# A change to a kernel

A Trainium2 kernel in Tile. Each change is traced through the code before it is run; then its result is given, and at the end why.

## The inputs

From the reference program:

~~~python
D_MODEL = 1024
BATCH = 1
SEQ = 256
DEPTH = 1
N_MEM = 256
HEAD_DIM = 64
FOX_HEADS = D_MODEL // HEAD_DIM
FOX_W = FOX_HEADS * HEAD_DIM
SB_HEADS = D_MODEL // HEAD_DIM
SB_W = SB_HEADS * HEAD_DIM
LRU_W = D_MODEL
LRU_BLOCKS = D_MODEL // HEAD_DIM
LRU_BW = LRU_W // LRU_BLOCKS
LRU_CONV = 4
LRU_C = 8.0
MEM_HEADS = 4
MEM_HD = D_MODEL // MEM_HEADS
MEM_W = MEM_HEADS * MEM_HD
N_BRANCH = 4
BRANCH_W = D_MODEL
D_FF = ((8 * D_MODEL // 3 + 255) // 256) * 256
FFN_CONV = 3
Q_BLOCK = 128
EPS = 1e-6
N_IN = 3 * FOX_W + FOX_HEADS + 2 * LRU_W + 3 * SB_W + MEM_W + N_BRANCH * D_MODEL
DEPTH_2 = 2
GRID_W = 64
CTX_LEN = 256
BRANCH_W_2 = 512
NA_HEADS = 8
NA_DH = BRANCH_W_2 // NA_HEADS
NA_WIN_R = 8
NA_WIN_C = 16
DA_HEADS = 4
DA_DH = 64
DA_VD = 2 * DA_DH
DA_QK = DA_HEADS * 2 * DA_DH
GM_GROUPS = 4
GM_CHUNK = 128
GM_GW = BRANCH_W_2 // GM_GROUPS
N_BRANCH_2 = 3
N_EXPERTS = 16
EC_CAPACITY = 2
EXPERT_FF = 1024
ROPE_THETA = 10000.0
ROPE_AXIS = DA_DH // 2
N_MOD = 6
def setup_inputs(seed=0):
    out = dict(first_inputs(seed))
    for name, value in second_inputs(seed + 1).items():
        if name != "x":
            out[name + "_2"] = value
    return out
def setup_inputs(seed=0):
    import zlib
    import numpy as np
    out = dict(_drawn_inputs(seed))
    spreads = {}
    factors = {'attn_norm_g': 5.416,
     'mem_norm_g': 8.0,
     'fox_q_norm_g': 8.0,
     'fox_k_norm_g': 8.0,
     'lru_conv_b': 4.619,
     'lru_b_a': 21.411,
     'lru_b_x': 8.0,
     'mem_q_norm_g': 8.0,
     'mem_k_norm_g': 8.0,
     'b_gate': 8.0,
     'ffn_norm_g': 4.198,
     'ffn_conv_b': 8.0,
     'g_norm1_2': 3.32,
     'g_norm2_2': 4.277,
     'na_rpb_2': 25.742,
     'da_lam_q1_2': 7.172,
     'da_lam_k1_2': 8.0,
     'da_lam_q2_2': 5.335,
     'da_lam_k2_2': 43.196,
     'da_subln_g_2': 25.078,
     'gm_ln_g_2': 5.86,
     'gm_ln_b_2': 8.0,
     'gm_b_s_2': 3.535}
    for name, (base, spread) in spreads.items():
        noise = np.random.default_rng([zlib.crc32(name.encode()), seed]).standard_normal(out[name].shape)
        drawn = base * np.exp(spread * noise) if base else spread * noise
        out[name] = jnp.asarray(drawn.astype(out[name].dtype))
    for name, factor in factors.items():
        out[name] = (out[name] * factor).astype(out[name].dtype)
    return out
~~~

## The kernel

This version passes the check below. Parts that the changes do not touch are left out, as marked.

~~~python
import math
from contextlib import ExitStack
import numpy as np
import concourse.bass as bass
import concourse.tile as tile
from concourse import mybir
F32 = mybir.dt.float32
F32R = mybir.dt.float32r
BF16 = mybir.dt.bfloat16
I32 = mybir.dt.int32
AF = mybir.ActivationFunctionType
ALU = mybir.AluOpType
AX = mybir.AxisListType.X
PSUM = bass.MemoryType.PSUM
D = 1024
S = 256
KD = 8
# ... lines 18 to 25 left out
NE = 16
# ... lines 27 to 32 left out
def _pp_layout():
    o = 0
    for name, n in (
# ... lines 36 to 38 left out
        ("b_ada", 96), ("g1", 16), ("g2", 16), ("subln", 2), ("lamq", 8), ("g_final", 8), ("cc", 16),
# ... lines 40 to 45 left out
def _cc_layout():
    o = 0
    for name, n in (("ident", 128), ("perm", 128), ("ropec", 256), ("ropes", 256),
                    ("namask", 64), ("iota", 32), ("sidx", 1), ("bones", 2)):
# ... lines 50 to 53 left out
PLAN = {"start": 2, "every": 6, "ffn": 5, "L0": 5, "moe": 12, "L1": 8}
class K:
    def __init__(self, tc, a, dbg=None):
        self.tc, self.nc, self.a = tc, tc.nc, a
        self.dbg = dbg or {}
    def dump(self, name, src, view=None):
        if name in self.dbg:
            d = self.dbg[name]
            self.nc.sync.dma_start(d if view is None else view(d), src)
    def act(self, out, in_, func=AF.Copy, **k):
        return self.nc.scalar.activation(out, in_, func, **k)
    def tt(self, out, a, b, op, eng=None):
        return (eng or self.nc.vector).tensor_tensor(out=out, in0=a, in1=b, op=op)
    def ts(self, out, a, s1, s2, op0, op1=None, eng=None):
        e = eng or self.nc.vector
# ... lines 69 to 76 stand in the diff
        self.act(h, src)
        self.tt(l, src, h.bitcast(F32), ALU.subtract, eng)
    def parts(self, src, c0, n, KT):
        nc = self.nc
        for k0 in range(0, KT, 8):
            kk = min(8, KT - k0)
            w = self.ring.tile([128, 2048], F32, tag="w", name="w")[:, :kk * n]
            nc.sync.dma_start(w.rearrange("p (k n) -> p k n", k=kk),
                              src[k0 * 128:(k0 + kk) * 128, c0:c0 + n].rearrange("(k p) c -> p k c", p=128))
            self.pump()
            for k1 in range(0, kk, 4):
                k2 = min(4, kk - k1)
                f = slice(0, k2 * n)
                wh = self.spl.tile([128, 1024], F32R, tag="wh", name="wh")
                wl = self.spl.tile([128, 1024], F32R, tag="wl", name="wl")
# ... lines 92 to 94 left out
        return self.ps.tile([128, 512], F32, tag="mm", name="mm", bufs=3)
    def fm(self, src, c0, n, xh, xl, T, use, KT=KD):
# ... lines 97 to 114 left out
    def tm(self, src, c0, n, xh, xl, T, use, KT=KD):
# ... lines 116 to 151 left out
    def pipe(units, first, second, third, before=None):
        st = {}
        n = len(units)
        before = before or (lambda u: None)
# ... lines 156 to 186 left out
    def gtile(self, n=512, dt=F32):
        return self.gp.tile([128, 512], dt, tag="g", name="g")[:, :n]
    def rsqrt(self, ss, n, scale, eps):
        p = self.small
        x = p.tile([128, n], F32, tag="rs_x", name="rs_x", bufs=2)
        self.ts(x, ss, scale, eps, ALU.mult, ALU.add)
        y = p.tile([128, n], F32, tag="rs_y", name="rs_y", bufs=2)
        self.ts(y.bitcast(I32), x.bitcast(I32), -0.5, float(0x5F1FFFF9), ALU.mult, ALU.add)
        t = p.tile([128, n], F32, tag="rs_t", name="rs_t", bufs=2)
        self.tt(t, y, y, ALU.mult)
        self.stt(t, t, -0.703952253, x, ALU.mult, ALU.mult)
        self.stt(y, t, 0.703952253 * 2.38924456, y, ALU.add, ALU.mult)
        self.tt(t, y, y, ALU.mult)
        self.tt(x, t, x, ALU.mult)
        self.ts(t, x, 0.375, -1.25, ALU.mult, ALU.add)
        self.tt(t, t, x, ALU.mult)
        self.stt(y, t, 1.875, y, ALU.add, ALU.mult)
        return y
    def square(self, acc, x, k):
        if k == 0:
            self.act(acc, x[:, 0], AF.Square)
        else:
            sq = self.sqp.tile([128, 256], F32, tag="sq", name="sq") if self.sqp else self.gtile(256)
            self.act(sq, x[:, k], AF.Square)
            self.tt(acc, acc, sq, ALU.add)
    def rms_tok(self, xs, accs=None, idle=False):
        n = 2 * len(xs)
        st = self.ps.tile([128, 512], F32, tag="pv", name="pv", bufs=1)
        if not (accs or idle):
            accs = [self.gtile(256) for _ in xs]
            for acc, x in zip(accs, xs):
                for k in range(KD):
                    self.square(acc, x, k)
        for i, x in enumerate(xs):
            for k in range(1 if accs else KD):
                if accs:
                    sq = accs[i]
                else:
                    sq = self.gtile(256)
                    self.act(sq, x[:, k], AF.Square)
                for t in range(2):
                    self.mm(st[:, 2 * i + t:2 * i + t + 1], sq[:, t * 128:(t + 1) * 128], self.ones,
                            i + k + t == 0, t == 1 and i == len(xs) - 1 and (k == KD - 1 or accs is not None))
        return self.rsqrt(st[:, :n], n, 1.0 / D, EPS)
    def rms_bc(self, xs, accs=None, idle=False):
        y = self.rms_tok(xs, accs, idle)
        n = 2 * len(xs)
# ... lines 234 to 244 left out
    def norm_split(self, x, g, xh, xl, accs=None, idle=False):
        bc = self.rms_bc([x], accs, idle)
        for k in range(KD):
            h = self.gtile(256)
            self.stt(h, x[:, k], g[:, k:k + 1], bc, ALU.mult, ALU.mult)
            self.act(xh[:, k], h)
            self.tt(xl[:, k], h, xh[:, k].bitcast(F32), ALU.subtract, (self.nc.vector, self.nc.gpsimd)[k % 2])
    def mod_split(self, xs, halves, A, sh, xh, xl, accs=None, idle=False):
        bc = self.bc or self.rms_bc(xs, accs, idle)
        self.bc = None
        for k in range(KD):
            for j, (i, x) in enumerate(zip(halves, xs)):
                t = slice(i * 256, (i + 1) * 256)
                h = self.gtile(256)
                self.stt(h, x[:, k], A[:, k, i:i + 1], bc[:, j * 256:(j + 1) * 256], ALU.mult, ALU.mult)
                self.act(xh[:, k, t], h, AF.Identity, bias=sh[:, k, i:i + 1])
                if k % 2:
                    self.act(h, h, AF.Identity, bias=sh[:, k, i:i + 1])
                    self.tt(xl[:, k, t], h, xh[:, k, t].bitcast(F32), ALU.subtract, self.nc.gpsimd)
                else:
                    self.stt(xl[:, k, t], h, sh[:, k, i:i + 1], xh[:, k, t].bitcast(F32), ALU.add, ALU.subtract)
    def softmax(self, s, n, P, scaled=True):
        sm = self.small
        nm = sm.tile([128, 1], F32, tag="nm", name="nm", bufs=4)
        self.nc.vector.tensor_reduce(out=nm, in_=s[:, :n], op=ALU.max, axis=AX, negate=True)
        su = sm.tile([128, 1], F32, tag="su", name="su", bufs=4)
        self.act(P[:, :n], s[:, :n], AF.Exp, bias=nm, accum_out=su)
        r = sm.tile([128, 1], F32, tag="r", name="r", bufs=4)
        self.nc.vector.reciprocal(r, su)
        if scaled:
            self.ts(P[:, :n], P[:, :n], r, None, ALU.mult)
        return r
    def gsplit(self, x):
        n = x.shape[1]
        h, l = self.gtile(n, F32R), self.gtile(n, F32R)
# ... lines 280 to 290 left out
    def run(self):
        nc, tc, a = self.nc, self.tc, self.a
        with ExitStack() as st:
# ... lines 294 to 296 left out
            self.small = pool("small", 1)
# ... lines 298 to 317 left out
    def setup(self):
# ... lines 319 to 333 left out
        self.sidx = c("sidx", 1)
# ... lines 335 to 349 left out
    def block1(self):
        nc, tc, a = self.nc, self.tc, self.a
        X = self.X
        with ExitStack() as st:
# ... lines 354 to 357 left out
            self.tmp = pool("b1tmp", 2)
# ... lines 359 to 362 left out
            self.hl = per.tile([128, KD, 256], F32R, name="hl")
            self.mix = per.tile([128, KD, 256], F32, name="mix")
            self.norm_split(X, self.P("attn_g", 8), self.hh, self.hl, idle=True)
# ... lines 366 to 369 left out
            self.ts(self.bgh, self.P("b_gate", 32), 0.5, None, ALU.mult)
# ... lines 371 to 378 left out
            def use(m, ps):
                self.stt(X[:, m], ps, 0.5, X[:, m], ALU.mult, ALU.add)
            self.squares(self.fm(a["w_out"], 0, D, mh, ml, 256, use), X)
# ... lines 382 to 396 left out
    def merge1(self, n):
        a = self.a
        yh, yl = self.o[n]
        first = n == 1
        ths = {}
        for half in range(4):
            def use_g(m, ps, half=half):
                mm = half * 2 + m
                th = self.tmp.tile([128, 256], F32, tag="th", name="th", bufs=4)
# ... lines 406 to 408 left out
            def use_b(m, ps, half=half):
                mm = half * 2 + m
                if first:
                    self.stt(self.mix[:, mm], ths[mm], 1.0, ps, ALU.add, ALU.mult)
                else:
                    t = self.tmp.tile([128, 256], F32, tag="mt", name="mt")
                    self.stt(t, ths[mm], 1.0, ps, ALU.add, ALU.mult)
                    self.tt(self.mix[:, mm], self.mix[:, mm], t, ALU.add)
                if n == 3:
                    self.split(self.mh[:, mm], self.ml[:, mm], self.mix[:, mm])
            yield from self.fm(a["w_in"], C_GT + n * D + half * 256, 256, self.hh, self.hl, 256, use_g)
            yield from self.fm(a["w_branch"][n], half * 256, 256, yh, yl, 256, use_b)
# ... lines 421 to 426 left out
    def fox_qk(self, name, c0, g):
        raw = self.a8().rearrange("p (c t f) -> p c t f", c=4, t=2)
        ss = self.small.tile([128, 4, 2, 4], F32, tag="fss", name="fss", bufs=2)
        def use(c, t, ps):
            self.act(raw[:, c // 256], ps)
            sq = self.gtile()
# ... lines 433 to 435 left out
        yield from self.tm(self.a["w_in"], c0, D, self.hh, self.hl, 256, use)
        self.pend.append(self.fox_norm(name, raw, ss, g))
    def fox_norm(self, name, raw, ss, g):
# ... lines 439 to 443 left out
        for c in range(5):
# ... lines 445 to 452 left out
            if c < 4:
                n = self.gtile().rearrange("p (t h f) -> p t h f", t=2, h=4)
                rv = raw[:, c].rearrange("p t (h f) -> p (t h) f", h=4)
                yv = y[:, c].rearrange("p t h -> p (t h)").unsqueeze(2).to_broadcast([128, 8, 64])
                self.tt(n.rearrange("p t h f -> p (t h) f"), rv, yv, ALU.mult)
                last = n, c
            yield
    def log1p_exp_neg(self, e, n):
        t, r, s, s2, q = (self.small.tile([128, 32], F32, tag=f"lp{i}", name=f"lp{i}")[:, :n] for i in range(5))
        self.ts(t, e, 2.0, None, ALU.add)
        self.nc.vector.reciprocal(r, t)
        self.tt(s, e, r, ALU.mult)
        self.tt(s2, s, s, ALU.mult)
        self.ts(q, s2, 1.0 / 19, None, ALU.mult)
        for c in (17, 15, 13, 11, 9, 7, 5, 3):
            self.stt(q, q, 1.0 / c, s2, ALU.add, ALU.mult)
        self.ts(s, s, 2.0, None, ALU.mult)
        self.stt(q, q, 1.0, s, ALU.add, ALU.mult)
        return q
    def forget(self):
# ... lines 473 to 479 left out
        ps = self.bank()[:, :256]
        for k in range(KD):
            self.mm(ps, wh[:, k], self.hh[:, k], k == 0, False)
            self.mm(ps, wh[:, k], self.hl[:, k], False, False)
            self.mm(ps, wl[:, k], self.hh[:, k], False, k == KD - 1)
        b = self.P("b_forget", 1)[0:16]
        z16, one = self.gtile(256)[0:16], self.gtile(256)[0:16]
# ... lines 487 to 491 left out
        z, e = (self.small.tile([128, 32], F32, name=f"fg{i}") for i in range(2))
# ... lines 493 to 496 left out
        self.stt(z, z, 0.0, L, ALU.min, ALU.subtract)
# ... lines 498 to 500 left out
        cum, c1 = self.gtile(256)[0:16], self.gtile(256)[0:16]
# ... lines 502 to 506 left out
        for i in range(3):
            pi, ni = pos[32 * i:32 * i + 16], neg[32 * i:32 * i + 16]
            nc.vector.tensor_copy(pi, cum)
            self.ts(ni, pi, -1.0, None, ALU.mult)
            if i < 2:
                nc.vector.tensor_copy(c1, pi)
                self.tt(cum, cum, c1, ALU.subtract)
        self.o["forget"] = pos, neg
        yield
    def y_pair(self, yh, yl, k, pv, scale=1.0):
        if isinstance(scale, float) and scale == 1.0:
            self.act(yh[:, k], pv)
            self.tt(yl[:, k], pv, yh[:, k].bitcast(F32), ALU.subtract)
        else:
            self.act(yh[:, k], pv, AF.Copy if isinstance(scale, float) else AF.Identity, scale=scale)
            self.stt(yl[:, k], pv, scale, yh[:, k].bitcast(F32), ALU.mult, ALU.subtract)
    def fox_proj(self):
        gq = self.small.tile([128, 1], F32, name="gq")
        self.ts(gq, self.P("fox_qg", 1), 0.125, None, ALU.mult)
        yield from self.fox_qk("fq", C_FQ, gq)
        yield from self.fox_qk("fk", C_FK, self.P("fox_kg", 1))
        yield from self.v_tm("fv", C_FV, D, self.hh, self.hl)
    def pv_pair(self, pv, v, hp, pts):
        for i, cs in ((0, slice(0, 256)), (1, slice(128, 256))):
            for j in range(2):
                vh = slice((2 * hp + j) * 64, (2 * hp + j) * 64 + 64)
                self.mm(pv[64 * j:64 * j + 64, cs], v[:, i, vh], pts[j][:, 256 * i:256 * i + (cs.stop - cs.start)],
                        i == 0, i == 1)
    def fox_attn(self):
# ... lines 536 to 538 left out
        yh, yl = o[0] = self.yt(F32R), self.yt(F32R)
        def scores(hp):
            Ps = []
            ss = self.pair()
            for j, s in enumerate(ss):
                r = slice(64 * j, 64 * j + 64)
                self.mm(s[:, 0:128], q[r, hp, 0:128], k[r, hp, 0:128], True, False)
            for j, s in enumerate(ss):
                r = slice(64 * j, 64 * j + 64)
                self.mm(s[:, 128:384], q[r, hp, 128:256], k[r, hp], False, False)
            for j, s in enumerate(ss):
# ... lines 550 to 557 left out
                P = self.gtile(384)
                self.softmax(s, 128, P)
                self.softmax(s[:, 128:], 256, P[:, 128:])
                Ps.append(P)
            return Ps
        def out(hp, pts):
            pv = self.ps.tile([128, 512], F32, tag="pv", name="pv", bufs=1)[:, :256]
            self.pv_pair(pv, v, hp, pts)
            self.y_pair(yh, yl, hp, pv)
        yield from self.pipe(range(8), scores, lambda hp, Ps: self.turn(Ps, 3), out)
    def turn(self, Ps, n):
        pts = []
        for P in Ps:
# ... lines 571 to 573 left out
            pt = self.gtile(n * 128)
            self.nc.vector.tensor_copy(pt, tp[:, :n * 128])
            pts.append(pt)
# ... lines 577 to 580 left out
    def sb_proj(self):
# ... lines 582 to 584 left out
        yield from self.fm(a["w_in"], C_SQ, D, self.hh, self.hl, 256,
                lambda m, ps: self.act(q[:, m], ps, AF.Copy, scale=0.125))
        yield from self.fm(a["w_in"], C_SK, D, self.hh, self.hl, 256, lambda m, ps: self.act(k[:, m], ps))
        self.o["s"] = q, k
        yield from self.v_tm("sv", C_SV, D, self.hh, self.hl)
    def sb_attn(self):
        nc, o = self.nc, self.o
        (q, k), v = o["s"], o["sv"]
        yh, yl = o[2] = self.yt(F32R), self.yt(F32R)
# ... lines 594 to 627 left out
    def gelu2(self, out, x, eng=None):
# ... lines 629 to 640 left out
    def lru_proj(self):
        nc, a = self.nc, self.a
        W = 259
# ... lines 644 to 656 left out
    def lru(self):
# ... lines 658 to 668 left out
        sm = self.small
# ... lines 670 to 674 left out
        sp = sm.tile([128, 8], F32, name="sp")
# ... lines 676 to 708 left out
        yh, yl = self.o[1] = self.yt(F32R), self.yt(F32R)
# ... lines 710 to 757 left out
    def mem_attn(self):
# ... lines 759 to 761 left out
        yh, yl = o[3] = self.yt(F32R), self.yt(F32R)
# ... lines 763 to 793 left out
    def ffn(self, per, tmp):
        nc, a, X = self.nc, self.a, self.X
        self.tmp = tmp
        hh = per.tile([128, KD, 256], F32R, name="fhh")
        hl = per.tile([128, KD, 256], F32R, name="fhl")
# ... lines 799 to 803 left out
        W = 258
# ... lines 805 to 835 left out
    def mods(self):
        nc, a, g = self.nc, self.a, self.glob
        sm = self.small
# ... lines 839 to 860 left out
    def mod_cols(self, i, j, sb):
        nc, sm = self.nc, self.small
# ... lines 863 to 869 left out
        self.tt(self.mod[i][:, 2 * j:2 * j + 2], t, bb.unsqueeze(2).to_broadcast([128, 2, 2]), ALU.add)
# ... lines 871 to 876 left out
    def factor(self, i, c, nm, g, o):
        t = c[nm] = self.small.tile([128, 8, 2], F32, name=f"{nm}{i}")
        gv = self.P(g, 16)[:, i * 8:i * 8 + 8]
        for m in range(2):
            self.stt(t[:, :, m], self.mod[i][:, o:o + 8, m], 1.0, gv, ALU.add, ALU.mult)
    def consts2(self, i, c):
        mod = self.mod[i]
        self.factor(i, c, "A2", "g2", 32)
        gt = self.small.tile([128, 8, 2], F32, name=f"gt1h{i}")
        self.ts(gt, mod[:, 16:24], 0.5, None, ALU.mult)
        c["gt1h"], c["gt2"], c["sh2"] = gt, mod[:, 40:48], mod[:, 24:32]
    def consts1(self, i, c):
        sm = self.small
        self.factor(i, c, "A1", "g1", 8)
        c["sh1"] = self.mod[i][:, 0:8]
        lq = self.P("lamq", 8)[0:64, 4 * i:4 * i + 4]
        pr = sm.tile([64, 2], F32, name=f"lpr{i}")
        self.tt(pr, lq[:, 0:2], lq[:, 2:4], ALU.mult)
        ps = self.ps.tile([128, 512], F32, tag="pv", name="pv", bufs=1)
        self.mm(ps[:, 0:2], self.ones[0:64].to_broadcast([64, 128]), pr)
        le = sm.tile([128, 2], F32, name=f"le{i}")
        self.act(le, ps[:, 0:2], AF.Exp)
        lam = sm.tile([128, 1], F32, name=f"lamv{i}")
        li = 0.8 - 0.6 * math.exp(-0.3 * i)
        self.ts(lam, le[:, 0:1], li, None, ALU.add)
        self.tt(lam, lam, le[:, 1:2], ALU.subtract)
        c["lam"] = lam
        sg = sm.tile([128, 1], F32, name=f"sg{i}")
        self.ts(sg, self.P("subln", 2)[:, i:i + 1], 1.0 - li, None, ALU.mult)
        c["sg"] = sg
    def layer(self, i):
# ... lines 908 to 910 left out
        self.T = T = 256 if last else 512
        mst = ExitStack()
        with ExitStack() as st:
# ... lines 914 to 934 left out
            self.tmp = pool("ltmp", 2, mid)
# ... lines 936 to 941 left out
            self.hh, self.hl = self.hh2, self.hl2
            if i == 0:
                self.mod_split([X], [0], c["A1"], c["sh1"], self.hh, self.hl, self.accs)
                self.fill_in(PLAN["L0"])
            else:
                self.mod_split([X], [0], c["A1"], c["sh1"], self.hh, self.hl, idle=True)
# ... lines 948 to 968 left out
            def use(m, ps):
                self.stt(X[:, m], ps[:, 0:256], c["gt1h"][:, m, 0:1], X[:, m], ALU.mult, ALU.add)
                if not last:
                    self.stt(self.XC[:, m], ps[:, 256:512], c["gt1h"][:, m, 1:2], self.XC[:, m], ALU.mult, ALU.add)
# ... lines 973 to 978 left out
            for done in self.fm(a["w_out_2"][i], 0, D, Two(mh), Two(ml), T, use):
# ... lines 980 to 995 left out
    def fmt(self, name, src, c0, T, scale=1.0):
        out = self.o[name] = self.slot(name).rearrange("p (k t) -> p k t", k=4)
        yield from self.fm(src, c0, 512, self.hh, self.hl, T, lambda m, ps: self.act(out[:, m], ps, AF.Copy, scale=scale))
    def tmt(self, name, src, c0):
        names = [name] if name in self.slots else [name + "0", name + "1"]
        ts = [self.slot(nm).rearrange("p (t f) -> p t f", f=512) for nm in names]
        n = 4 // len(ts)
        self.o[name] = lambda t: ts[t // n][:, t % n]
        yield from self.tm(src, c0, 512, self.hh, self.hl, 512,
                           lambda c, t, ps: self.act(ts[t // n][:, t % n:t % n + 2, c:c + 256], ps))
    def y4(self, n):
        return [self.slot(f"y{n}{p}", F32R).rearrange("p (k t) -> p k t", k=4) for p in "hl"]
    def na_proj(self, w):
        T = self.T
# ... lines 1010 to 1014 left out
        yield from self.fm(w, 2048, 512, self.hh, self.hl, T, use_q)
        if self.i:
            self.mod_split([self.XC], [1], self.c["A1"], self.c["sh1"], self.hh, self.hl)
        yield from self.fmt("nk", w, 0, 512)
        yield from self.tmt("nv", w, 512)
    def na_attn(self):
        nc, a, i, T, o = self.nc, self.a, self.i, self.T, self.o
        q, k, v = o["nq"], o["nk"], o["nv"]
        yh, yl = o[0] = self.y4(0)
        rp = a["na_rpb"][i]
        bias = {}
        def load(hp):
            bias[hp] = []
            for j in range(2):
                h = 2 * hp + j
                bt = self.gtile(384).rearrange("p (j c) -> p j c", j=6)
# ... lines 1031 to 1034 left out
                self.tt(bt, bt, self.namask[:, None, :].to_broadcast([128, 6, 64]), ALU.add, nc.gpsimd)
                bias[hp].append(bt)
        def scores(u):
# ... lines 1038 to 1041 left out
            qs = slice(half * 256 + qb * 128, half * 256 + qb * 128 + 128)
# ... lines 1043 to 1046 left out
            ks = slice(0, 512) if half == 0 else slice(256, 512)
            rows = [slice(64 * j, 64 * j + 64) for j in range(2)]
            self.mm3_pair([s[:, :nk * 128] for s in ss], [(at(qp, r, qs), at(kp, r, ks)) for r in rows])
            for j, s in enumerate(ss):
                if half == 0:
                    b = bias[hp][j][:, 2 - 2 * qb:6 - 2 * qb].rearrange("p j c -> p (j c)")
                    self.tt(s[:, 0:256], s[:, 0:256], b, ALU.add)
                P = self.gtile(nk * 128)
                self.softmax(s, nk * 128, P)
                Ps.append(P)
# ... lines 1057 to 1063 left out
        def out(u, pts):
# ... lines 1065 to 1069 left out
            for t in range(nk):
                for j in range(2):
                    vh = slice((2 * hp + j) * 64, (2 * hp + j) * 64 + 64)
# ... lines 1073 to 1076 left out
            hs = slice(half * 256, half * 256 + 256)
            if half:
                self.y_pair(yh[:, :, hs], yl[:, :, hs], hp, pv[0])
            else:
                sp = lambda t: t.rearrange("p k (r c) -> p k r c", c=64)
                self.y_pair(sp(yh[:, :, hs]), sp(yl[:, :, hs]), hp, self.flip(pv[0]))
# ... lines 1083 to 1089 left out
    def rope(self, x):
        for m in range(4):
# ... lines 1092 to 1094 left out
            t = self.tmp.tile([128, 256], F32, tag="mt", name="mt")
            self.tt(t, ps, self.ropes, ALU.mult)
            self.tt(xm, xm, self.ropec, ALU.mult, self.nc.gpsimd)
            self.tt(xm, xm, t, ALU.add)
            yield
    def da_proj(self, w):
        T = self.T
        yield from self.fmt("dq", w, 2560, T, 0.125)
        self.pend.append(self.rope(self.o["dq"]))
        yield from self.fmt("dk", w, 1024, 512)
        self.pend.append(self.rope(self.o["dk"]))
        yield from self.tmt("dv", w, 1536)
    def da_attn(self):
        nc, T, c, oo = self.nc, self.T, self.c, self.o
        q, k, v = oo["dq"], oo["dk"], oo["dv"]
        yh, yl = oo[1] = self.y4(1)
        oh, ss, parts = {}, {}, {}
        def before(u):
            half, h, qb = u
            if qb == 0:
                qs, ks = slice(half * 256, half * 256 + 256), slice(half * 256, 512)
                parts[0] = self.gsplit(q[:, h, qs]), self.gsplit(k[:, h, ks])
        def scores(u):
# ... lines 1118 to 1122 left out
            rows = [slice(64 * cc, 64 * cc + 64) for cc in range(2)]
            self.mm3_pair([s[:, :n] for s in ss],
                          [([t[rr, qb * 128:qb * 128 + 128] for t in qp], [t[rr] for t in kp]) for rr in rows])
            for s in ss:
                E = self.gtile()
                r.append(self.softmax(s, n, E, False))
                e.append(E)
            self.tt(r[1], r[1], c["lam"], ALU.mult)
            self.ts(e[1][:, :n], e[1][:, :n], r[1], None, ALU.mult)
            self.stt(e[0][:, :n], e[0][:, :n], r[0], e[1][:, :n], ALU.mult, ALU.subtract)
            return e[0]
        def out(u, pts):
# ... lines 1135 to 1137 left out
            if h == 0 and qb == 0:
                oh[half] = self.tmp.tile([128, 4, 2, 128], F32, tag="o", name="o", bufs=1)
                ss[half] = self.small.tile([128, 4, 2], F32, tag="dss", name="dss", bufs=2)
# ... lines 1141 to 1145 left out
            sq = self.gtile(128)
            self.act(sq, o[:, h, qb], AF.Square, accum_out=ss[half][:, h, qb:qb + 1])
            if h == 3 and qb == 1:
                y = self.rsqrt(ss[half].rearrange("p h q -> p (h q)"), 8, 1.0 / 128, EPS).rearrange("p (h q) -> p h q", h=4)
                for h in range(4):
                    for qb in range(2):
                        self.ts(o[:, h, qb], o[:, h, qb], y[:, h, qb:qb + 1], None, ALU.mult)
        def norm(half):
            o = oh[half]
            for h in range(4):
# ... lines 1156 to 1158 left out
                hs = slice(half * 256, half * 256 + 256)
                self.y_pair(yh[:, :, hs], yl[:, :, hs], h, tp, c["sg"])
# ... lines 1161 to 1172 left out
    def gm_proj(self, w):
        T = self.T
        vt = self.slot("vt").rearrange("p (t f) -> p t f", f=512)
        yield from self.tm(w, 3584, 512, self.hh, self.hl, T, lambda c, t, ps: self.gelu2(vt[:, t:t + 2, c:c + 256], ps))
        ug = self.slot("ug").rearrange("p (k t) -> p k t", k=4)
        yield from self.fm(w, 3072, 512, self.hh, self.hl, T, lambda m, ps: self.gelu2(ug[:, m], ps))
        self.o["g"] = vt, ug
    def gm_gate(self):
        nc, a, i, T = self.nc, self.a, self.i, self.T
        vt, ug = self.o["g"]
        nt = T // 128
        lg, lb, bs = self.gtile(), self.gtile(), self.gtile()
# ... lines 1185 to 1187 left out
        ws = self.gtile().rearrange("p (g t) -> p g t", g=4)
        nc.gpsimd.dma_start(ws, a["gm_wT"][i])
        ag = self.small.tile([128, nt, 2], F32, name=f"ag{i}")
        for t in range(nt):
            st = self.small.tile([128, 6], F32, tag="bn", name="bn", bufs=2)
            nc.vector.bn_stats(out=st, in_=vt[:, t])
            nc.vector.bn_aggr(out=ag[:, t], in_=st)
        var = self.small.tile([128, nt], F32, name=f"var{i}")
        nc.vector.tensor_copy(var, ag[:, :, 1])
        y = self.rsqrt(var, nt, 1.0, 4 * EPS)
        yh, yl = self.o[2] = self.y4(2)
        for t in range(nt):
            v = vt[:, t]
            self.ts(v, v, ag[:, t, 0:1], y[:, t:t + 1], ALU.subtract, ALU.mult)
            self.tt(v, v, lg, ALU.mult)
            self.tt(v, v, lb, ALU.add)
# ... lines 1204 to 1206 left out
            m = self.gtile()
            self.tt(m, ps, bs, ALU.add)
            f = self.gtile()
            ts_ = slice(t * 128, t * 128 + 128)
            fv = f.rearrange("p (g t) -> p g t", g=4)
            self.stt(fv, m.rearrange("p (g t) -> p g t", g=4), 0.5, ug[:, :, ts_], ALU.mult, ALU.mult)
            self.split(yh[:, :, ts_], yl[:, :, ts_], fv)
            yield
    def merge2(self, w, n):
        T = self.T
        yh, yl = self.o[n]
# ... lines 1218 to 1220 left out
        if n == 2:
            self.mh, self.ml = ([self.slot(f"m{p}{j}", F32R).rearrange("p (k t) -> p k t", t=T) for j in range(2)]
                                for p in "hl")
        for q in range(4):
            ths = {}
            def use_g(m, ps):
                th = self.tmp.tile([128, T], F32, tag="th", name="th", bufs=3)
                self.act(th, ps, AF.Tanh, scale=0.5)
                ths[m] = th
            def use_b(m, ps, q=q):
                mm = 2 * q + m
                if n == 0:
                    self.stt(self.mix[mm], ths[m], 1.0, ps, ALU.add, ALU.mult)
                else:
                    t = ths[m]
                    self.stt(t, t, 1.0, ps, ALU.add, ALU.mult)
                    self.tt(self.mix[mm], self.mix[mm], t, ALU.add)
                if n == 2:
                    self.split(self.mh[mm // 4][:, mm % 4], self.ml[mm // 4][:, mm % 4], self.mix[mm])
            yield from self.fm(w, 4096 + n * D + q * 256, 256, self.hh, self.hl, T, use_g)
            yield from self.fm(self.a["w_branch_2"][self.i][n], q * 256, 256, yh, yl, T, use_b, KT=4)
    def moe_pre(self, i):
        nc, a, c, sm = self.nc, self.a, self.c, self.small
        ns = 2 - i
        wr = sm.tile([128, KD, NE], F32, tag="wr", name="wr")
        nc.gpsimd.dma_start(wr, a["w_router"][i].rearrange("(k p) e -> p k e", p=128))
        self.wrA = sm.tile([128, 2, KD, NE], F32, tag="wrA", name="wrA")
        self.lgc = sm.tile([128, 2, NE], F32, tag="lgc", name="lgc")
        ps = self.ps.tile([128, 512], F32, tag="pv", name="pv", bufs=1)
        for m in range(ns):
            self.tt(self.wrA[:, m], wr, c["A2"][:, :, m:m + 1].to_broadcast([128, KD, NE]), ALU.mult)
# ... lines 1252 to 1254 left out
        nc.vector.tensor_copy(self.lgc[:, :ns], ps[:, :ns * NE].rearrange("p (m e) -> p m e", m=ns))
        ps = self.ps.tile([128, 512], F32, tag="pv", name="pv", bufs=1)
# ... lines 1257 to 1263 left out
        self.A2p = sm.tile([128, KD, 4], F32, tag="A2p", name="A2p")
# ... lines 1265 to 1267 left out
        T, R = 256 * ns, 32 * ns
        lt = self.lp("l", [128, 4096], F32)
        if ns == 2:
            self.XC = lt[:, :2048].rearrange("p (k t) -> p k t", k=KD)
            nc.gpsimd.dma_start(self.XC, a["ctxT"].rearrange("(k p) t -> p k t", p=128))
        else:
            self.xt = lt[:, :2048].rearrange("p (t d) -> p t d", d=D)
        self.sel = lt[:R, 2048:2048 + 512 * ns].rearrange("p (s r) -> p s r", r=128)
        self.slot2, self.aff2 = lt[:R, 3072:3072 + T], lt[:R, 3584:3584 + T]
        nc.gpsimd.dma_start(self.sel, a[f"sel{i}"])
        nc.gpsimd.memset(self.slot2, 0.0)
        nc.gpsimd.memset(self.aff2, 0.0)
        self.xs = [self.X, self.XC][:ns]
        self.lg = self.ps.tile([128, 512], F32, tag="s", name="s", bufs=2)
    def moe_front(self, k):
        nt = 2 * len(self.xs)
        for acc, x in zip(self.accs, self.xs):
            self.square(acc, x, k)
        for t in range(nt):
            self.mm(self.lg[:, t * NE:(t + 1) * NE], self.xs[t // 2][:, k, (t % 2) * 128:(t % 2) * 128 + 128],
                    self.wrA[:, t // 2, k], k == 0 and t == 0, k == KD - 1 and t == nt - 1)
    def moe(self, i, st):
        nc, tc, a, X = self.nc, self.tc, self.a, self.X
        last = i == 1
        ns = 1 if last else 2
        T = 256 * ns
        R = 32 * ns
        pool = lambda name, bufs, **k: st.enter_context(
            tc.tile_pool(name=f"{name}{i}", bufs=bufs, reuse_waits="tile", **k))
        c, sm = self.c, self.small
        xs, slot2, aff2, sel, lg = self.xs, self.slot2, self.aff2, self.sel, self.lg
        nt = 2 * ns
        self.sqp = None
        self.gp = pool("mg", 5 if last else 4)
        per = pool("mper", 1)
        sT = per.tile([128, 2, R], F32, name="sT")
        xt = self.xt if last else per.tile([128, nt, D], F32, name="xt")
# ... lines 1305 to 1307 left out
        with tc.tile_pool(name=f"mh{i}", bufs=1, reuse_waits="tile") as hp:
            af = hp.tile([128, 2, R], F32, name="af")
            nc.vector.memset(af, 0.0)
            one = hp.tile([R, 256], F32, name="mone")
            nc.vector.memset(one, 1.0)
            rs = self.rms_tok(xs, self.accs)
            lv = hp.tile([128, ns, 2, NE], F32, name="lv")
            self.tt(lv.rearrange("p m t e -> p (m t) e"), lg[:, :nt * NE].rearrange("p (t e) -> p t e", e=NE),
                    rs.unsqueeze(2).to_broadcast([128, nt, NE]), ALU.mult)
            self.tt(lv, lv, self.lgc[:, :ns].unsqueeze(2).to_broadcast([128, ns, 2, NE]), ALU.add)
# ... lines 1318 to 1321 left out
            self.tt(e, lv, mx.unsqueeze(2).to_broadcast([128, nt, NE]), ALU.subtract)
# ... lines 1323 to 1326 left out
            for m in range(ns):
                self.tt(af[:, :, 32 * m:32 * m + NE], e[:, 2 * m:2 * m + 2],
                        su[:, 2 * m:2 * m + 2].unsqueeze(2).to_broadcast([128, 2, NE]), ALU.mult)
            tp = self.ps.tile([128, 512], F32, tag="tp", name="tp", bufs=2)
            for j in range(2):
                self.transpose(tp[0:R, j * 128:(j + 1) * 128], af[:, j])
            aT = hp.tile([R, 256], F32, name="aT")
            nc.vector.tensor_copy(aT, tp[0:R, :256])
            cur = aT
            for rd in range(CAP // 8):
                m8 = sm.tile([R, 8], F32, tag="m8", name="m8", bufs=2)
                nc.vector.max(out=m8, in_=cur)
                nx = hp.tile([R, 256], F32, name=f"tk{rd % 2}", tag=f"tk{rd % 2}")
                nc.vector.match_replace(out=nx, in_to_replace=m8, in_values=cur, imm_value=-1.0)
                cur = nx
            selm = hp.tile([R, 256], F32, name="selm")
            self.ts(selm, cur, -1.0, None, ALU.is_equal)
            slot = hp.tile([R, 256], F32, name="slot")
            nc.vector.tensor_tensor_scan(out=slot, data0=one, data1=selm, initial=0.0, op0=ALU.mult, op1=ALU.add)
            self.tt(slot, slot, selm, ALU.mult)
            tp = self.ps.tile([128, 512], F32, tag="tp", name="tp", bufs=2)
            for j in range(2):
                self.transpose(tp[:, j * R:(j + 1) * R], slot[:, j * 128:(j + 1) * 128])
            nc.vector.tensor_copy(sT, tp[:, :2 * R].rearrange("p (j r) -> p j r", j=2))
            for t in range(nt):
                for kq in range(2):
                    tp = self.ps.tile([128, 512], F32, tag="s", name="s", bufs=2)
                    for k in range(4):
                        self.transpose(tp[:, k * 128:(k + 1) * 128],
                                       xs[t // 2][:, 4 * kq + k, (t % 2) * 128:(t % 2) * 128 + 128])
                    for k2 in range(2):
                        f = slice(kq * 512 + k2 * 256, kq * 512 + k2 * 256 + 256)
# ... lines 1359 to 1361 left out
            for m in range(ns):
                rr, t = slice(32 * m, 32 * m + 32), slice(256 * m, 256 * m + 256)
                nc.gpsimd.tensor_copy(slot2[rr, t], slot[rr])
                nc.gpsimd.tensor_copy(aff2[rr, t], aT[rr])
        if not last:
            self.fill_in(PLAN["moe"])
        self.tmp = tmp = pool("mtmp", 2)
        cnt = [0]
        def wraw(src, k2):
            w = wbufs[cnt[0] % len(wbufs)]
            cnt[0] += 1
            if not isinstance(w, bass.AP):
                w = w.tile([128, 2048], F32, tag="w", name="w")
            w = w.rearrange("p (k n) -> p k n", k=2)
            nc.sync.dma_start(w, src[k2 * 256:(k2 + 1) * 256].rearrange("(p k) n -> p k n", k=2))
            return w
        xin = None
# ... lines 1379 to 1385 stand in the diff
                            self.iota[:, None, None, :].to_broadcast([128, ns, 4, 32]), ALU.is_equal)
                xin = tmp.tile([128, KD, 4, ns, 32], F32, tag="xin", name="xin")
                for k in range(KD):
                    ps = self.ps.tile([128, 512], F32, tag="s", name="s", bufs=2)[:, :ns * 128]
                    for m in range(ns):
                        for j in range(2):
                            self.mm(ps[:, m * 128:(m + 1) * 128], xt[:, 2 * m + j, k * 128:(k + 1) * 128],
                                    OH[:, j, m].rearrange("p e s -> p (e s)"), j == 0, j == 1)
                    for m in range(ns):
                        pm = ps[:, m * 128:(m + 1) * 128].rearrange("p (e s) -> p e s", e=4)
                        A, sh = self.A2p[:, k, m:m + 1], self.A2p[:, k, 2 + m:3 + m]
                        if m == 0:
                            self.act(xin[:, k, :, m], pm, AF.Identity, bias=sh, scale=A)
                        else:
                            self.ts(xin[:, k, :, m], pm, A, sh, ALU.mult, ALU.add)
            if e == 0:
                self.flush()
# ... lines 1403 to 1412 stand in the diff
                        wt = wraw(w, k2)
                        for kk in range(2):
                            k = 2 * k2 + kk
# ... lines 1416 to 1423 stand in the diff
                for k2 in range(4):
                    w1t, w3t = wraw(w1, k2), wraw(w3, k2)
                    for kk in range(2):
                        k = 2 * k2 + kk
                        for q in range(4):
                            wt = (w1t, w3t)[q // 2]
                            self.mm(ps[32 * q:32 * q + 32], xe(k), wt[:, kk, (q % 2) * 512:(q % 2 + 1) * 512],
                                    k == 0, k == KD - 1)
                g1, g3 = ps[0:64], ps[64:128]
                hs = slice(0, 64)
            nh = hs.stop
            th = self.gtile()
            self.act(th[hs], g1, AF.Tanh, scale=0.5)
            sl = self.gtile()
# ... lines 1438 to 1446 stand in the diff
                self.transpose(tp[:, j * nh:(j + 1) * nh], hid[hs, j * 128:(j + 1) * 128])
            hT = tmp.tile([128, 4, 2, R], F32, tag="hT", name="hT")
            nc.vector.tensor_copy(hT, tp[:, :4 * nh].rearrange("p (j c r) -> p j c r", j=4, c=2))
            ps = self.bank()
            NQ = 128 // R
            W = D // NQ
            for k2 in range(4):
                wt = wraw(w2, k2)
                for kk in range(2):
                    k = 2 * k2 + kk
                    for q in range(NQ):
# ... lines 1458 to 1476 stand in the diff
                self.bc = self.rms_bc([xs[0]], idle=True)
# ... lines 1478 to 1484 stand in the diff
        nc = self.nc
        with self.tc.tile_pool(name="fin", bufs=3, reuse_waits="tile") as self.gp:
            bc = self.rms_bc([self.X], idle=True)
            g = self.P("g_final", 8)
            ov = self.a["out"].rearrange("(k p) t -> p k t", p=128)
            for k in range(KD):
                self.stt(self.X[:, k], self.X[:, k], g[:, k:k + 1], bc, ALU.mult, ALU.mult)
                nc.sync.dma_start(ov[:, k], self.X[:, k])
def host_arrays(inp):
    f = lambda n: np.asarray(inp[n])
    col = lambda v: np.ascontiguousarray(v).reshape(-1, 128).T
    pad = lambda v: np.concatenate([v, np.zeros((128 - v.shape[0],) + v.shape[1:], v.dtype)], 0)
    pp = [
        col(f("attn_norm_g")), col(f("mem_norm_g")),
# ... lines 1499 to 1537 left out
def selectors(n):
    R = 32 * n
    NS = 128 // R
    sel = np.zeros((R, NE // NS, 128), np.float32)
    for p in range(NE // NS):
        for row in range(128):
            e = p * NS + row // R
            m = (row % R) // 32
            sel[32 * m + e, p, row] = 1.0
    return sel
# ... lines 1548 to 1563 left out
def kernel(**inputs):
# ... lines 1565 to 1570 left out
    a["out"] = nc.dram_tensor("out_T", (D, S), F32, kind="ExternalOutput").ap()
# ... lines 1572 to 1575 left out
~~~

## The check

Each version is built for the chip and then run in the instruction-level simulator with its race detector on. The run must end, and the outputs must be finite and agree with the reference within bounds. A version can fail by a data race, a semaphore race, a deadlock, NaN or inf, wrong values, a read of memory that it has not written, or a refusal by the build. The simulator fills memory that was never written with NaN and refuses most reads of bytes that still belong to an earlier tile. Tile gives a tile its slot at its first write; tiles of one tag take their slots in the order in which the code first writes them, while other ready work may be reordered; a deadlock over slots is found when the kernel is built.

## Change 1, to the kernel above

~~~diff
--- before.py
+++ after.py
@@ -69,8 +69,8 @@
         if op1 is None:
             return e.tensor_scalar(out, a, s1, None, op0=op0)
         return e.tensor_scalar(out, a, s1, s2, op0=op0, op1=op1)
-    def stt(self, out, a, s, b, op0, op1, eng=None):
-        return (eng or self.nc.vector).scalar_tensor_tensor(out=out, in0=a, scalar=s, in1=b, op0=op0, op1=op1)
+    def stt(self, out, a, s, b, op0, op1, eng=None, **k):
+        return (eng or self.nc.vector).scalar_tensor_tensor(out=out, in0=a, scalar=s, in1=b, op0=op0, op1=op1, **k)
     def mm(self, out, lhsT, rhs, start=True, stop=True):
         return self.nc.tensor.matmul(out, lhsT, rhs, start=start, stop=stop)
     def split(self, h, l, src, eng=None):
@@ -1379,7 +1379,7 @@
         NS = 128 // R
         for e in range(NE):
             if e % 4 == 0:
-                OH = tmp.tile([128, 2, ns, 4, 32], F32, tag="OH", name="OH")
+                OH = tmp.tile([128, 2, ns, 4, 32], F32, tag="OH", name="OH", bufs=1)
                 for j in range(2):
                     row = sT[:, j].rearrange("p (m r) -> p m r", m=ns)[:, :, e:e + 4]
                     self.tt(OH[:, j], row.unsqueeze(3).to_broadcast([128, ns, 4, 32]),
@@ -1403,10 +1403,11 @@
             xe = lambda k: xin[:, k, e % 4].rearrange("p m s -> p (m s)")
             w1, w3, w2 = a["w_e1"][i][e], a["w_e3"][i][e], a["w_e2"][i][e]
             if e % NS == 0:
-                ys = tmp.tile([128, D], F32, tag="ys", name="ys")
+                yh, yl = (tmp.tile([128, D], F32R, tag=f"ys{p}", name=f"ys{p}", bufs=1) for p in "hl")
+                G, gate = self.picks(e // NS, slot2, aff2, sel, T)
             eo = (e % NS) * R
             if not last:
-                G = []
+                gs = []
                 for w in (w1, w3):
                     ps = self.bank()
                     for k2 in range(4):
@@ -1416,8 +1417,8 @@
                             for q in range(2):
                                 self.mm(ps[64 * q:64 * q + 64], xe(k), wt[:, kk, q * 512:(q + 1) * 512],
                                         k == 0, k == KD - 1)
-                    G.append(ps)
-                g1, g3 = G
+                    gs.append(ps)
+                g1, g3 = gs
                 hs = slice(0, 128)
             else:
                 ps = self.bank()
@@ -1438,9 +1439,12 @@
             so = sl if not last else sl[64:128]
             self.stt(so, th[hs], 1.0, g1, ALU.add, ALU.mult)
             hid = self.gtile()
+            ge = tmp.tile([128, 1], F32, tag="ge", name="ge", bufs=2)
+            for j in range(2):
+                self.ts(ge[R * j:R * j + R], gate[eo:eo + R], 0.5, None, ALU.mult, None, nc.gpsimd)
             fo = lambda x: x.rearrange("p (j n k) -> p j k n", j=2, k=2)
             for j in range(2):
-                self.stt(hid[hs].rearrange("p (j k n) -> p j k n", j=2, k=2)[:, j], fo(so)[:, j], 0.5, fo(g3)[:, j],
+                self.stt(hid[hs].rearrange("p (j k n) -> p j k n", j=2, k=2)[:, j], fo(so)[:, j], ge[hs], fo(g3)[:, j],
                          ALU.mult, ALU.mult)
             tp = self.ps.tile([128, 512], F32, tag="tp", name="tp", bufs=2)
             for j in range(4):
@@ -1458,19 +1462,25 @@
                         self.mm(ps[R * q:R * q + R, :W], hT[:, k % 4, k // 4], wt[:, kk, q * W:(q + 1) * W],
                                 k == 0, k == KD - 1)
             for q in range(NQ):
-                self.act(ys[eo:eo + R, q * W:(q + 1) * W], ps[R * q:R * q + R, :W])
+                f = slice(q * W, (q + 1) * W)
+                self.act(yh[eo:eo + R, f], ps[R * q:R * q + R, :W])
+                self.tt(yl[eo:eo + R, f], ps[R * q:R * q + R, :W], yh[eo:eo + R, f].bitcast(F32), ALU.subtract)
             if e % NS == NS - 1:
-                self.scatter(i, e // NS, ys, slot2, aff2, sel, T, xs, c["gt2"])
-    def scatter(self, i, pi, ys, slot2, aff2, sel, T, xs, gt2):
-        nc, tmp = self.nc, self.tmp
+                self.scatter(e // NS, yh, yl, G, xs, c["gt2"])
+    def picks(self, pi, slot2, aff2, sel, T):
+        nc = self.nc
         sp = self.ps.tile([128, 512], F32, tag="s", name="s", bufs=2)[:, :T]
         self.mm(sp, sel[:, pi], slot2)
         ap = self.ps.tile([128, 512], F32, tag="s", name="s", bufs=2)[:, :T]
         self.mm(ap, sel[:, pi], aff2)
         af = self.gtile(T)
         self.act(af, ap)
-        G = self.gtile(T)
-        self.stt(G, sp, self.sidx, af, ALU.is_equal, ALU.mult)
+        G = self.tmp.tile([128, T], F32R, tag="G", name="G", bufs=1)
+        self.ts(G, sp, self.sidx, None, ALU.is_equal)
+        gate = self.tmp.tile([128, 1], F32, tag="gate", name="gate", bufs=2)
+        self.stt(af, G.bitcast(F32), 1.0, af, ALU.mult, ALU.mult, accum_out=gate)
+        return G, gate
+    def scatter(self, pi, yh, yl, G, xs, gt2):
         ns = len(xs)
         for ms in ([0], [1]) if ns == 2 and pi == NE // 2 - 1 else [range(ns)]:
             if ms == [1]:
@@ -1478,7 +1488,9 @@
             for d in range(KD):
                 ps = self.ps.tile([128, 512], F32, tag="s", name="s", bufs=2)
                 t = slice(256 * ms[0], 256 * ms[-1] + 256)
-                self.mm(ps[:, t], ys[:, d * 128:(d + 1) * 128], G[:, t])
+                f = slice(d * 128, d * 128 + 128)
+                self.mm(ps[:, t], yh[:, f], G[:, t], True, False)
+                self.mm(ps[:, t], yl[:, f], G[:, t], False, True)
                 for m in ms:
                     self.stt(xs[m][:, d], ps[:, m * 256:m * 256 + 256], gt2[:, d, m:m + 1], xs[m][:, d], ALU.mult, ALU.add)
     def final(self):
~~~

### Trace

1. Hunks in diff order.
- `stt` takes `**k` and passes it to `scalar_tensor_tensor`.
- `OH` goes from the pool's 2 buffers to `bufs=1`.
- `ys` becomes `yh, yl`, F32R, tags `ysh`/`ysl`, one slot each. `G, gate = self.picks(...)` now runs at the start of each expert group.
- The Python list `G` of PSUM banks becomes `gs`.
- A new `ge` [128,1] (2 slots) is filled by two GpSimd `tensor_scalar` instructions. It replaces the immediate 0.5 in the `hid` product.
- The evacuation of the w2 product becomes an `act` into `yh` and a subtraction into `yl`.
- `scatter` is split. `picks` makes `sp` and `ap` (PSUM tag `s`), `af` (gtile), `G` [128,T] F32R (tag `G`, 1 slot) and `gate` [128,1] (2 slots).
- The scatter product becomes two F32R matmuls into `ps[:, t]`.

2. `stt` keyword. Every old call passes no extra keyword, so those instructions are unchanged. Only the `gate` call supplies `accum_out`.

3. Space in `mtmp`. For ns=2, `OH` is 2*2*4*32*4 = 2048 bytes, so one slot fewer frees 2048. `ys` was 2*4096, and `ysh`+`ysl` are 4096+4096, the same. `G` adds 512*4 = 2048. What remains is four small [128,1] slots. For ns=1 the figures are 1024 freed and 1024 added. Growth is only those small slots, and the full total cannot be formed from the printed lines.

4. One-slot `OH`: can its reuse block? It is written at e=0, 4, 8, 12, and its readers are the xin matmuls in the same `e % 4 == 0` block. All of them are written before the next `OH`, so the slot frees without needing later work.

5. One-slot `G`, `ysh`, `ysl`. In layer 0, R=64 and NS=2. At e=0 they are allocated and `G` is written; at e=1 `scatter` reads them; at e=2 `picks` writes the next `G`. The last pair is e=14 and e=15. In layer 1, NS=4, with groups starting at 0, 4, 8, 12 and scatters at 3, 7, 11, 15. The previous scatter's matmuls always precede the new first write, so there is no cycle. The split last scatter, `[0]` then `[1]`, runs `rms_bc` between; that needs neither `G` nor a y slot.

6. PSUM tag `s`, two banks. `sp` and `ap` take both. `self.act(af, ap)` frees one and `self.ts(G, sp, ...)` the other. Neither needs a third `s` bank. The `g` ring has 4 slots in layer 0; `af` is finished after the `gate` instruction, before `th`, `sl` and `hid` need slots. This closes.

7. Row meaning of `gate`. `selectors` sets row -> expert `p*NS + row//R`, and m = (row%R)//32. So rows eo..eo+R belong to expert e, with eo = 0 or 64 in layer 0 and 0, 32, 64, 96 in layer 1. Each row of `G` is 1 at its token, and the accumulated product with `af` is intended as that token's affinity. The summing behaviour of `accum_out` on this instruction is not shown in the printed code; the `act` calls use the same name for a sum. Scaling a hidden row before the linear w2 product equals scaling G afterwards. Is unwritten data summed? `slot2` and `aff2` were memset whole in `moe_pre`, so no.

8. `ge` coverage. Layer 0: j=0 writes 0:64 and j=1 writes 64:128, both from `gate[eo:eo+64]`; `ge[hs]` reads 0:128. Layer 1: j writes 0:32 and 32:64; `ge[hs]` reads 0:64. All bytes read are written. Rows of `g1` are `ps[64q...]` in layer 0, and `ps[32q...]`, q=0,1, in layer 1, which repeats the expert's rows per half as `ge` does. Both operands are SBUF, so GpSimd meets no PSUM. Its input and output start at different partitions (for instance 64 to 0); the Trainium skill does not say this is barred. The producer of `gate` is on VectorE, and Tile orders that edge.

9. Start partitions of the `hid` instruction: do all SBUF inputs agree?
- Layer 0: `so = sl` starts at 0, `ge[hs]` at 0, and `g3` is a PSUM bank. They agree.
- Layer 1: `so = sl if not last else sl[64:128]` gives in0 in SBUF from partition 64. `g3 = ps[64:128]` is PSUM from 64. `hs = slice(0, 64)` makes the pointer scalar `ge[0:64]`, in SBUF from partition 0.

10. Does a rule bear on that? The Trainium skill's VectorE page states that the compiler back end compares the start partitions of the SBUF inputs, pointer scalar included, of `scalar_tensor_tensor`, and refuses with NCC_IBIR297 when they differ. The only exemption mentioned is a pointer scalar in PSUM; `ge` comes from `tmp`, an SBUF pool. Before the change the scalar was the immediate 0.5, so only in0 was an SBUF input. The new operand creates 64 against 0, for all sixteen experts of layer 1, j=0 and j=1. Nothing moves `ge` to partition 64: its writes end at `ge[32:64]`, so rows 64 and up are never written in this layer.

11. Could the neighbouring instruction show that mixed starts are accepted? `self.stt(so, th[hs], 1.0, g1, ...)` has in0 at 0 and g1 at 0; only the output sits at 64. The passing instruction keeps `so` with `g3` at 64. Inputs agree in each case and offer no counterexample.

12. Other new inputs. In the `gate` instruction `G` and `af` both start at 0, and output `af` equals in1 element for element. `yl[eo:...] = ps[R*q:...] - yh[eo:...]` has one PSUM and one SBUF input, so the SBUF comparison has a single member; layer 1 mixes `ps` 0..96 with `yh` eo. The printed `y_pair` does the same kind of subtraction with equal starts, so this mix is new, but the stated comparison covers only SBUF inputs. `yh` and `yl` are fully written over the group before scatter.

13. Scatter matmuls. `yh` starts with True, False and `yl` follows with False, True, in one bank with the same columns; both operands are F32R. `G` holds only 0 and 1, exact in any rounding, and `yl` carries the remainder. The numbers should hold.

14. Weighing. Slots, initialisation, arithmetic and ordering close. The certain defect is the layer 1 `hid` instruction: SBUF in0 from partition 64 beside an SBUF pointer scalar from partition 0. It does not depend on schedule and precedes any run. The forecast is a refusal by the build; what remains open is whether the check's build applies that comparison.

Verdict before the run: the build refuses it (chance of passing: 17 in 100).

### Result

The version passed the check. It also gave the right result on a Trainium2 chip.

## Why change 1 passed

A near version was refused by the build:

~~~text
ValueError: Not enough space for pool "lc1" with 24 kb per partition, max_allocated=0 in MemoryType.SB. There was 23.875 kb per partition left
  Pool allocated at kernel.py:915
  line 1585, in kernel: K(tc, a).run()
  line 293, in run: with ExitStack() as st:
~~~

From that version to this one:

~~~diff
--- before.py
+++ after.py
@@ -1440,5 +1440,5 @@
             self.stt(so, th[hs], 1.0, g1, ALU.add, ALU.mult)
             hid = self.gtile()
-            ge = sm.tile([128, 1], F32, tag="ge", name="ge", bufs=2)
+            ge = tmp.tile([128, 1], F32, tag="ge", name="ge", bufs=2)
             for j in range(2):
                 self.ts(ge[R * j:R * j + R], gate[eo:eo + R], 0.5, None, ALU.mult, None, nc.gpsimd)
@@ -1478,5 +1478,5 @@
         G = self.tmp.tile([128, T], F32R, tag="G", name="G", bufs=1)
         self.ts(G, sp, self.sidx, None, ALU.is_equal)
-        gate = self.small.tile([128, 1], F32, tag="gate", name="gate", bufs=2)
+        gate = self.tmp.tile([128, 1], F32, tag="gate", name="gate", bufs=2)
         self.stt(af, G.bitcast(F32), 1.0, af, ALU.mult, ALU.mult, accum_out=gate)
         return G, gate
~~~

The narrowest place is SBUF space in layer 1. `self.small = pool("small", 1)` is opened in `run`; the near version put `ge` and `gate` there, each with `bufs=2`. The refusal names pool "lc1": it needs 24 kb per partition and 23.875 kb were left, so 0.125 kb, or 128 bytes, were missing. Four slots of 32 bytes each would be exactly that; the slot size is likely, since no printed line gives it.

The two differing lines take both tags from `tmp` instead. That pool is opened inside `moe` by `self.tmp = tmp = pool("mtmp", 2)`, through the caller's exit stack. Its slots therefore do not count when layer 1 allocates "lc1", and in layer 0's `mtmp` the single-slot `OH` frees the 2048 bytes that `G` takes. The deciding rule is from the message: a pool must fit in what the open pools leave.

The values hold too. `gate[eo:eo + R]` picks the expert's rows, both `ge` halves are written before `ge[hs]` is read, and the row factor commutes with the w2 product. `G` holds only 0 and 1, and `yh` plus `yl` carry the expert output.

The trace in hindsight. Steps 10 and 14 went wrong. Step 9 read the partitions rightly: `so = sl if not last else sl[64:128]` starts at 64 and `ge[hs]` at 0, both in SBUF. It was assumed that the stated NCC_IBIR297 comparison decides this check. The build accepted the kernel and the chip gave the right result, so the page and the result disagree on this instruction; why is not shown. The page's hang rule does not apply here either: it needs two SBUF tensor inputs, and `g3` lies in PSUM, leaving one tensor and a pointer scalar.

Step 3 recounted correctly (2048 bytes freed and taken in layer 0, 1024 in layer 1) but asked only whether `mtmp` grew. It did not ask which pool the four small slots enlarge, or how long that pool stays open. `pool("small", 1)` in `run`, against `pool("mtmp", 2)` in `moe`, showed that difference, though the 23.875 kb margin came only with the message.

To carry over. When a change adds even [128,1] tiles, check which pool holds them and which later pools must fit while it is open. Where a page's compiler refusal concerns an SBUF pointer scalar at another start partition than the SBUF tensor, as here in `scalar_tensor_tensor`, treat it as a risk rather than a certain refusal by this build.
